# A change to a kernel

A Trainium2 kernel in raw Bass. Each change is traced through the code before it is run; then its result is given, and at the end why.

## The inputs

From the reference program:

~~~python
D_MODEL = 1024
BATCH = 1
SEQ = 512
DEPTH = 1
CTX_LEN = 256
GRID_W = 64
F_GROUPS = 4
F_GROUP_DIM = 128
F_DIM = F_GROUPS * F_GROUP_DIM
NQK_HEADS = 4
NV_HEADS = 8
DK = 128
DV = 128
QK_DIM = NQK_HEADS * DK
V_DIM = NV_HEADS * DV
QKV_DIM = 2 * QK_DIM + V_DIM
CONV_K = 3
CHUNK = 64
BETA_OFF = QKV_DIM
A_OFF = BETA_OFF + 2 * NV_HEADS
GDN_IN_COLS = A_OFF + 2 * NV_HEADS
Z_OFF = GDN_IN_COLS
F_OFF = Z_OFF + V_DIM
GA_OFF = F_OFF + F_DIM
GB_OFF = GA_OFF + D_MODEL
IN_COLS = GB_OFF + D_MODEL
N_EXPERTS = 32
TOP_K = 4
D_EXPERT = D_MODEL
SWIGLU_ALPHA = 1.702
SWIGLU_LIMIT = 7.0
MOE_BLOCK = 128
EPS = 1e-6
DEPTH_2 = 2
HEAD_DIM = 64
NA_HEADS = 4
SW_HEADS = 6
SW_KV_HEADS = 2
AX_HEADS = 6
AX_KV_HEADS = 2
MIX_WIDTH = (NA_HEADS + SW_HEADS + AX_HEADS) * HEAD_DIM
NA_WIN_ROWS = 8
NA_WIN_COLS = 16
SW_RADIUS = 128
BLOCK = 128
T5_BUCKETS = 32
T5_MAX_DIST = 128
ROPE_THETA = 10000.0
FFN_HIDDEN = ((8 * D_MODEL + 3 * 256 - 1) // (3 * 256)) * 256
IN_WIDTH = sum(IN_SPLITS)
def setup_inputs(seed=0):
    out = dict(first_inputs(seed))
    for name, value in second_inputs(seed + 1).items():
        if name != "x":
            out[name + "_2"] = value
    return out
def setup_inputs(seed=0):
    import zlib
    import numpy as np
    out = dict(_drawn_inputs(seed))
    spreads = {}
    factors = {'ctx': 8.0,
     'c_ctx': 8.0,
     'norm1_g': 3.558,
     'gdn_norm_g': 5.773,
     'b_router': 5.091,
     'b_gate': 8.0,
     'b_up': 8.0,
     'b_down': 8.0,
     'g_attn_2': 8.0,
     'rpb_na_2': 7.161,
     'sink_sw_2': 8.0,
     't5_table_2': 8.0,
     'gq_ax_2': 8.0,
     'gk_ax_2': 8.0,
     'g_group_2': 8.0,
     'g_ffn_2': 8.0,
     'g_final_2': 5.451}
    for name, (base, spread) in spreads.items():
        noise = np.random.default_rng([zlib.crc32(name.encode()), seed]).standard_normal(out[name].shape)
        drawn = base * np.exp(spread * noise) if base else spread * noise
        out[name] = __import__('jax').numpy.asarray(drawn.astype(out[name].dtype))
    for name, factor in factors.items():
        out[name] = (out[name] * factor).astype(out[name].dtype)
    return out
~~~

## The kernel

This version passes the check below. Parts that the changes do not touch are left out, as marked.

~~~python
from contextlib import ExitStack
import numpy as np
import concourse.bass as bass
from concourse import mybir
F32 = mybir.dt.float32
F32R = mybir.dt.float32r
I32 = mybir.dt.int32
U32 = mybir.dt.uint32
ACT = mybir.ActivationFunctionType
ALU = mybir.AluOpType
AX = mybir.AxisListType
P = 128
D = 1024
KD = D // P
SEQ = 512
NT = SEQ // P
CTX = 256
NC = CTX // P
GRID_W = 64
ROWS = SEQ // GRID_W
EPS = 1e-6
BANK = 512
NQK, NV, DH = 4, 8, 128
QKV = (2 * NQK + NV) * DH
# ... lines 25 to 27 left out
NG = 4
GA_OFF = F_OFF + NG * P
GB_OFF = GA_OFF + D
NE, TOPK = 32, 4
# ... lines 32 to 34 left out
LO_ROW = 32
LAYERS = 2
HD = 64
NA_H, SW_H, AX_H, KV_H = 4, 6, 6, 2
# ... lines 39 to 43 left out
LEVELS = 7
class Pair:
    def __init__(self, hi, lo):
        self.hi, self.lo = hi, lo
    def __getitem__(self, at):
        return Pair(self.hi[at], self.lo[at])
def pair(make, name, shape):
    return Pair(make(name + "_hi", shape, F32R), make(name + "_lo", shape, F32R))
def matmul3(nc, out, lhs, rhs, start, stop):
    nc.tensor.matmul(out, lhs.hi, rhs.hi, start=start, stop=False)
    nc.tensor.matmul(out, lhs.hi, rhs.lo, start=False, stop=False)
    return nc.tensor.matmul(out, lhs.lo, rhs.hi, start=False, stop=stop)
class Shared:
    pass
class Stage:
    def __init__(self, nc, name, sems, rings=(), pool_dma=()):
        self.nc, self.name, self.sems, self.rings, self.pool_dma = nc, name, sems, rings, pool_dma
    def __enter__(self):
        self.stack = ExitStack()
        self.handles = []
        def sem(label):
            h = self.nc.alloc_semaphore(f"{self.name}_{label}", num=FIRST_SEM + len(self.handles))
            self.handles.append(h)
            return h
        made = {label: sem(label) for label in self.sems}
        for ring, n in self.rings:
            made[ring] = [sem(f"{ring}{i}") for i in range(n)]
        for label, n in self.pool_dma:
            made[label] = [self.nc.alloc_semaphore(f"{self.name}_{label}{i}") for i in range(n)]
            if n == 1:
                made[label] = made[label][0]
        self.s = made
        return self
    def sb(self, name, shape, dtype=F32):
        return self.stack.enter_context(self.nc.sbuf_tensor(f"{self.name}_{name}", shape, dtype))
    def block(self):
        self.blk = self.stack.enter_context(ExitStack())
        return self.blk.enter_context(self.nc.Block())
    def __exit__(self, *exc):
        if exc[0] is not None:
            return False
        self.blk.close()
        self.nc.all_engine_barrier(sems_to_clear=range(FIRST_SEM, FIRST_SEM + len(self.handles)))
        for h in self.handles:
# ... lines 88 to 132 stand in the diff
                                                (I["b_mod_2"][0], I["g_attn_2"][0], I["g_ffn_2"][0]),
                                                (I["b_mod_2"][1], I["g_attn_2"][1], I["g_ffn_2"][1]))):
                pool.dma_start(g.bcol[:, i], bias.rearrange("(u p k) -> p u k", u=6, k=KD)).then_inc(s["norms"], 16)
                pool.dma_start(g.ng[:, i, 0, :], column(na)).then_inc(s["norms"], 16)
                pool.dma_start(g.ng[:, i, 1, :], column(nb)).then_inc(s["norms"], 16)
# ... lines 138 to 187 stand in the diff
            dve.wait_ge(s["colsb"], 1)
# ... lines 189 to 195 stand in the diff
    def __init__(self, nc, ctx):
        self.landed = [ctx.enter_context(nc.semaphore(f"ring{i}")) for i in range(RING)]
        self.base = 0
    def at(self, W):
        self.W = W
    def slot(self, n, src):
        v = self.W[:, (self.base + n) % RING, :]
        return v if len(src.shape) == 2 else v.rearrange("p (k n) -> p k n", n=src.shape[-1])
    def load(self, sp, n, src):
        sp.dma_start(self.slot(n, src), src).then_inc(self.landed[(self.base + n) % RING], 16)
    def wait(self, eng, n):
        eng.wait_ge(self.landed[(self.base + n) % RING], 16 * ((self.base + n) // RING + 1))
    def passed(self, stream):
        self.base += len(stream.sources)
class Stream:
    def __init__(self, pieces, mods=None, plan=None):
        self.sources, self.at, self.mod_at, self.mods = [], [], [], mods
        self.begun, self.pre = 0, 0
        for p, src in enumerate(pieces):
# ... lines 215 to 222 left out
    def mods_after(self, p):
        end = self.at[p + 1] if p + 1 < len(self.at) else len(self.sources)
        return [i for i, n in enumerate(self.mod_at) if self.at[p] < n < end]
    def feed(self, sp, ring, done, following):
        def load(n, src):
# ... lines 228 to 238 left out
    def begin(self, sp, ring):
        self.begun = min(RING, len(self.sources))
        for i in range(self.begun):
            ring.load(sp, i, self.sources[i])
# ... lines 243 to 258 left out
    t = pair(lambda n, shape, dtype: stack.enter_context(nc.sbuf_tensor(n, shape, dtype, side="right")), name, [P, 2, BANK])
# ... lines 260 to 264 left out
class ModUnits:
    sems = ["bred", "bout"]
    def __init__(self, nc, g, units):
# ... lines 268 to 270 left out
        steps = [2 if u in (2, 5) else 1 for _, u in units]
        self.before = [sum(steps[:i]) for i in range(len(steps) + 1)]
# ... lines 273 to 279 left out
    def accumulate(self, dve, ring, stream, i):
# ... lines 281 to 293 left out
            nc.vector.tensor_scalar(acc, piece, scalar, None, ALU.mult).then_inc(s["done"], 1)
        else:
            dve.wait_ge(s["done"], n - stream.pre)
            nc.vector.scalar_tensor_tensor(out=acc, in0=piece, scalar=scalar, in1=acc, op0=ALU.mult, op1=ALU.add).then_inc(s["done"], 1)
# ... lines 298 to 320 left out
    def finish(self, dve, q):
        nc, g, s = self.nc, self.g, self.s
        n, (m, u) = self.before[q], self.units[q]
        if u in (2, 5):
            for h in range(2):
                at = slice(h * BANK, (h + 1) * BANK)
                dve.wait_ge(s["bred"], n + h + 1)
                nc.vector.tensor_tensor(m.gate[:, u // 3, at], m.gate[:, u // 3, at], g.PS[:, 6 + h, :], ALU.add).then_inc(s["bout"], 1)
        else:
            col = m.modcol[:, u * KD:(u + 1) * KD, 0]
            dve.wait_ge(s["bred"], n + 1)
            nc.vector.tensor_tensor(col, g.PS[:, 6, 0:KD], m.bcol[:, u, :], ALU.add).then_inc(s["bout"], 1)
# ... lines 333 to 335 left out
def square_root(nc, g, act, t, junk, sem):
    nc.scalar.activation(junk, g.x[:, t, :], ACT.Square, accum_out=g.ss[:, t:t + 1]).then_inc(sem, 1)
    act.wait_ge(sem, t + 1)
    nc.scalar.activation(g.root[:, t:t + 1], g.ss[:, t:t + 1], ACT.Sqrt, bias=g.eps[:, 0:1], scale=1.0 / D)
def norm_stage(nc, g, name, src, tiles, gain, shift, dst, rows_out=None, begin=None, load=None, known=False, ahead=None, then=None):
    T = tiles * P
    F = 4
    split = isinstance(dst, Pair)
    with Stage(nc, name, ["sq", "rt", "rs", "xn", "tr", "full", "hia", "hid", "lo", "st", "ah"]) as st:
        s = st.s
        junk = st.sb("junk", [P, D])
        ss = st.sb("ss", [P, tiles])
        rt = g.root if known else st.sb("rt", [P, tiles])
        rs = st.sb("rs", [P, tiles])
        xn = st.sb("xn", [P, tiles, D])
        full = st.sb("full", [P, F, SEQ])
# ... lines 352 to 357 left out
        def _(act):
            def high(k):
                act.wait_ge(s["full"], k + 1)
                nc.scalar.copy(dst.hi[:, k, :], full[:, k % F, 0:T]).then_inc(s["hia"], 1)
# ... lines 362 to 380 left out
                nc.vector.reciprocal(rs[:, :], rt[:, 0:tiles]).then_inc(s["rs"], tiles)
# ... lines 382 to 386 left out
                nc.vector.tensor_scalar(xn[:, t, :], src[:, t, :], rs[:, t:t + 1], None, ALU.mult).then_inc(s["xn"], 1)
# ... lines 388 to 391 left out
                        nc.vector.tensor_copy(dst.hi[:, k, :], full[:, k % F, 0:T]).then_inc(s["hid"], 1)
# ... lines 393 to 395 left out
                    nc.vector.tensor_tensor(dst.lo[:, k, :], full[:, k % F, 0:T], dst.hi[:, k, :].bitcast(F32), ALU.subtract).then_inc(s["lo"], 1)
# ... lines 397 to 419 left out
                sp.wait_ge(s["st"], 16 * tiles)
# ... lines 421 to 434 left out
def linear_stage(nc, g, name, lhs, kc, tiles, nchunks, who, evac, stream, following=None, extra=None, after=None, residual=None, side=None,
                 banks=None, last_loads=None, first=None, ahead=None):
    RP = 4
    npc = kc // 2
    mods, ring = stream.mods, g.ring
    side = side or Side()
    banks = banks or (6 if mods else 8)
    with Stage(nc, name, ["piece", "mm", "hi", "done", "act", "dve", "ex", "after", "t", "sq", "ah"] + (mods.sems if mods else []) + side.sems) as st:
        s = st.s
        own, pre = int(first is not None), stream.pre
        WP = pair(st.sb, "WP", [P, RP - own, 2, BANK])
        if mods:
            mods.tiles(st, None)
        if residual is not None:
            tmp = st.sb("tmp", [P, 2, BANK])
            if residual.roots:
                junk = st.sb("junk", [P, D])
# ... lines 452 to 546 left out
                    nc.vector.tensor_tensor(w.lo, like(ring.slot(n, stream.sources[n]), w.hi), w.hi.bitcast(F32), ALU.subtract).then_inc(s["done"], 1)
# ... lines 548 to 585 left out
        self.nc, self.g, self.oT, self.gain = nc, g, oT, gain
# ... lines 587 to 612 left out
        self.nc, self.g, self.y, self.dst, self.end = nc, g, y, dst, pieces
# ... lines 614 to 627 left out
    def bank(self, n):
        return self.g.PS[:, (4, 5, 7)[n % 3], :].rearrange("p (k n) -> p k n", n=P)
# ... lines 630 to 640 left out
def qkv_stage(nc, g, I, uT, uTc, qkvT, scratch, W, taps):
    NM, R, RP, SL = QKV // P, 2, 3, 3
    NQ = 2 * NQK
# ... lines 644 to 646 left out
    T = CTX + SEQ
    HALF = T // 2
# ... lines 649 to 654 left out
        WP = pair(st.sb, "WP", [P, RP, KD, P])
# ... lines 656 to 663 left out
        at = 0
        def part(n, rows=P):
# ... lines 666 to 679 left out
        rt = part(HALF, 2 * NQ)
        rc = st.sb("rc", [2 * NQ, HALF])
        wv = I["w_in"][0].rearrange("(p k) n -> p k n", k=KD)
# ... lines 683 to 879 left out
            def scale(n):
                dve.wait_ge(s["bc"], n + 1)
                nc.vector.tensor_tensor(scaled(n), scaled(n), g.PS[:, scale_bank(n), 0:HALF], ALU.mult).then_inc(s["nrm"], 1)
# ... lines 883 to 966 left out
        T, B, Q, L1, X2, Pm = [st.sb(name, [P, 4, 4, P]) for name in ("T", "B", "Q", "L", "X", "Pm")]
# ... lines 968 to 985 left out
        def col(n, q, d, h, j=None):
# ... lines 987 to 1287 left out
def by_token_stage(nc, g, qkvT, uT, kept, sums):
    with Stage(nc, "bt", ["tr", "act", "dve"]) as st:
# ... lines 1290 to 1314 left out
        def _(act):
            for n in range(0, len(groups), 2):
                act.wait_ge(s["tr"], n + 1)
                nc.scalar.copy(place(n), g.PS[:, n % 8, :].rearrange("p (j n) -> p j n", n=P)).then_inc(s["act"], 1)
        @blk.vector
        def _(dve):
            for n in range(1, len(groups), 2):
                dve.wait_ge(s["tr"], n + 1)
                nc.vector.tensor_copy(place(n), g.PS[:, n % 8, :].rearrange("p (j n) -> p j n", n=P)).then_inc(s["dve"], 1)
HALF_SEQ, QUARTER = SEQ // 2, SEQ // 4
def fourier_stage(nc, g, w_in, dft_feat, dft_seq, uT, FT, following, o, rows):
    with Stage(nc, "fft", ["cs", "cl", "rows", "hi", "lo", "mm", "half", "sg", "zero", "fold", "g", "ga", "o", "oh", "sq", "ss", "rt", "rc"], [("w", NG)]) as st:
        s = st.s
        W = st.sb("W", [P, NG, KD, P])
        WP = pair(st.sb, "WP", [P, NG, KD, P])
        CS = st.sb("CS", [P, 2 * P])
        CL = st.sb("CL", [P, 4, HALF_SEQ])
        half = st.sb("half", [P, NG, HALF_SEQ])
        sg = st.sb("sg", [P, NG, 2, HALF_SEQ])
        middle = st.sb("middle", [P, NG, P])
        sq = st.sb("sq", [P, 2, NV, DH])
        ss = st.sb("ss", [P, NT, NV])
        rt = st.sb("rt", [P, NT, NV])
        rc = st.sb("rc", [P, NT, NV])
        flat = W[:, :, :, :].rearrange("p g k n -> p (g k n)")
        fold, G = [flat[:, n * NG * 4 * P:(n + 1) * NG * 4 * P].rearrange("p (g a n) -> p g a n", g=NG, a=4) for n in range(2)]
# ... lines 1341 to 1344 left out
        def _(sp):
            wv = w_in.rearrange("(p k) n -> p k n", k=KD)
            for gr in range(NG):
                sp.dma_start(W[:, gr], wv[:, :, F_OFF + gr * P:F_OFF + (gr + 1) * P]).then_inc(s["w"][gr], 16)
# ... lines 1349 to 1351 left out
            for dst, src in rows:
                sp.dma_start(dst, src).then_inc(s["rows"], 16)
            sp.wait_ge(s["rows"], 16 * len(rows))
        @blk.tensor
        def _(pe):
# ... lines 1357 to 1361 left out
            def features(gr):
                pe.wait_ge(s["fold"], gr + 1)
# ... lines 1364 to 1393 left out
        def _(act):
            def upper(gr):
                act.wait_ge(s["mm"], gr + 1)
                nc.scalar.copy(half[:, gr, :], g.PS[:, gr, HALF_SEQ:SEQ]).then_inc(s["half"], 1)
            def gather(gr):
                act.wait_ge(s["g"], gr + 1)
                nc.scalar.copy(G[:, gr], g.PS[:, 4 + gr, :].rearrange("p (a n) -> p a n", n=P)).then_inc(s["ga"], 1)
            def high(gr):
                act.wait_ge(s["o"], gr + 1)
                nc.scalar.copy(FT.hi[:, gr, :].rearrange("p (m e) -> p e m", e=2), g.PS[:, gr, :].rearrange("p (e m) -> p e m", e=2)).then_inc(s["oh"], 1)
            for gr in range(NG):
                act.wait_ge(s["w"][gr], 16)
                nc.scalar.copy(WP.hi[:, gr], W[:, gr]).then_inc(s["hi"], 1)
            for t in range(NT):
                if t >= 2:
                    act.wait_ge(s["ss"], t - 1)
                nc.scalar.activation(sq[:, t % 2], o[:, t], ACT.Square).then_inc(s["sq"], 1)
            act.wait_ge(s["ss"], NT)
            act.wait_ge(s["lo"], NG)
            nc.scalar.activation(rt[:, :, :], ss[:, :, :], ACT.Sqrt, bias=g.eps[:, 0:1], scale=1.0 / DH).then_inc(s["rt"], 1)
# ... lines 1414 to 1426 left out
        def _(dve):
            def folds(gr):
                dve.wait_ge(s["half"], gr + 1)
                nc.vector.tensor_tensor(sg[:, gr, 0, :], g.PS[:, gr, 0:HALF_SEQ], half[:, gr, :], ALU.add).then_inc(s["sg"], 1)
                nc.vector.tensor_tensor(sg[:, gr, 1, :], g.PS[:, gr, 0:HALF_SEQ], half[:, gr, :], ALU.subtract).then_inc(s["sg"], 1)
# ... lines 1432 to 1437 left out
                nc.vector.tensor_copy(fold[:, gr, 1, 0:1], sg[:, gr, 1, QUARTER:QUARTER + 1]).then_inc(s["fold"], 1)
# ... lines 1439 to 1442 left out
            for gr in range(NG):
                dve.wait_ge(s["hi"], gr + 1)
                nc.vector.tensor_tensor(WP.lo[:, gr], W[:, gr], WP.hi[:, gr].bitcast(F32), ALU.subtract).then_inc(s["lo"], 1)
            dve.wait_ge(s["lo"], NG)
            nc.vector.memset(fold[:, :, SUM_SIN, 0:1], 0.0).then_inc(s["zero"], 1)
            nc.vector.memset(middle[:, :, :], 0.0).then_inc(s["zero"], 1)
            for t in range(NT):
                dve.wait_ge(s["sq"], t + 1)
                nc.vector.reduce_sum(ss[:, t, :], sq[:, t % 2], AX.X).then_inc(s["ss"], 1)
            dve.wait_ge(s["rt"], 1)
            nc.vector.reciprocal(rc[:, :, :], rt[:, :, :]).then_inc(s["rc"], 1)
            dve.wait_ge(s["rc"], 1)
            dve.wait_ge(s["zero"], 2)
# ... lines 1456 to 1462 left out
def first_half(nc, g, I, C, scratch):
    def into(stack):
        return lambda name, shape, dtype=F32: stack.enter_context(nc.sbuf_tensor(name, shape, dtype))
    def halves(v, off=0):
        return [v[:, :, off + h * BANK:off + (h + 1) * BANK] for h in range(2)]
    def copy_out(dst):
        def out(e, c, t, bank):
            at = dst[:, t, c * BANK:(c + 1) * BANK]
            return nc.scalar.copy(at, bank) if e == "act" else nc.vector.tensor_copy(at, bank)
        return out
    win = I["w_in"][0]
    wv = win.rearrange("(p k) n -> p k n", k=KD)
    oacc = g.x[:, :, :].rearrange("p t (h n) -> p t h n", n=DH)
    with ExitStack() as big:
        base = nc.sbuf_base
        uT = pair(into(big), "uT", [P, KD, SEQ])
# ... lines 1479 to 1504 stand in the diff
            by_token_stage(nc, g, qkvT, uT, scratch.kept, scratch.sums)
            scan_stage(nc, g, qkvT, oacc, uT, scratch.kept, scratch.sums, scratch.ybuf)
        gy = into(big)("gy", [P, NT, D])
        gn = into(big)("gn", [P, 1])
        g.ring.at(into(big)("ringa", [P, RING, PIECE]))
        m1, m2 = g.mods[0], g.mods[1]
        ya = Stream(linear_pieces(halves(I["w_fourier_out"][0].rearrange("(k p) n -> p k n", p=P)), NG))
        zg = Stream(linear_pieces(halves(wv, Z_OFF) + halves(wv, GA_OFF) + halves(wv, GB_OFF), KD),
                    ModUnits(nc, g, [(m1, 2), (m1, 3), (m1, 4), (m1, 5), (m2, 0)]), evenly(5 * KD, 20))
        yb = Stream(linear_pieces(halves(I["w_gdn_out"][0].rearrange("(k p) n -> p k n", p=P)), KD),
                    ModUnits(nc, g, [(m2, 1)]), evenly(KD, 6))
        mo = Stream(linear_pieces(halves(I["w_merge_out"][0].rearrange("(p k) n -> p k n", k=KD)), KD),
                    ModUnits(nc, g, [(m2, 2)]), evenly(KD, 6))
        rows = [(gn[:, :], I["gdn_norm_g"].rearrange("o p -> p o"))] + \
               [(g.gates[:, 2 * i + j, :], b[0:1, (2 + 3 * j) * D:(3 + 3 * j) * D].to_broadcast([P, D]))
                for i, b in enumerate((I["b_mod"], I["b_mod_2"])) for j in range(2)]
        with ExitStack() as m3:
            FT = pair(into(m3), "FT", [P, NG, SEQ])
# ... lines 1523 to 1526 left out
        with ExitStack() as m4:
            gb = into(m4)("gb", [P, NT, D])
            oT = pair(into(m4), "oT", [P, NV, SEQ])
            with ExitStack() as m5:
                ga = into(m5)("ga", [P, 2, BANK])
                def gate_out(e, c, t, bank):
                    dst = ga[:, t % 2, :] if c < 4 else gb[:, t, (c % 2) * BANK:(c % 2 + 1) * BANK]
# ... lines 1534 to 1540 left out
                linear_stage(nc, g, "zg", lambda k, t: uT[:, k, t * P:(t + 1) * P], KD, NT, 6, lambda c, t: "act", gate_out, zg, yb, after=gated,
                             side=ScanColumns(nc, g, oT, gn[:, 0:1]), banks=4, first=first, ahead=first)
# ... lines 1543 to 1548 left out
def shape_tables():
    i = np.arange(P)
    ident = np.eye(P, dtype=np.float32)
    cum = np.stack([(i[:, None] <= i[None, :]), (i[:, None] >= i[None, :])], axis=1).astype(np.float32)
    lev = np.zeros((P, 2, LEVELS, P), np.float32)
# ... lines 1554 to 1559 left out
    selrow = np.zeros((2 * NV, 2 * NV, P), np.float32)
# ... lines 1561 to 1565 left out
    scale = 1.0 / np.sqrt(SEQ * P)
    even = 2 * np.pi * ((2 * i[:, None] * m[None, :]) % SEQ) / SEQ
    odd = 2 * np.pi * ((i[:, None] * (2 * m[None, :] + 1)) % SEQ) / SEQ
    turns = 1.0 - 2.0 * (m % 2)
# ... lines 1570 to 1573 left out
def common(nc, ctx, I):
    def sb(name, shape, dtype=F32):
        return ctx.enter_context(nc.sbuf_tensor(name, shape, dtype))
    g = Shared()
    g.PS = ctx.enter_context(nc.psum_tensor("PS", [P, 8, BANK], F32))
    g.cleared = ctx.enter_context(nc.semaphore("rows_cleared"))
    g.kept = ctx.enter_context(nc.semaphore("columns_kept"))
    g.tables = ctx.enter_context(nc.semaphore("tables_landed"))
    g.early = ctx.enter_context(nc.semaphore("qkv_begun"))
    g.ring = Ring(nc, ctx)
    g.x = sb("x_sb", [P, NT, D])
    g.ident = sb("ident", [P, P])
    g.ones = sb("ones", [P, P])
    g.eps = sb("eps", [P, 1])
    g.onecol = sb("onecol", [P, 1])
    g.modcol = sb("modcol", [P, 6 * KD, 2])
    g.gain = sb("gain", [P, 2, 2, KD])
    g.gates = sb("gates", [P, 4, D])
    g.silu = sb("silu", [P, 3, KD])
    g.ss = sb("ss", [P, NT])
    g.root = sb("root", [P, NT])
    g.bcol = sb("bcol", [P, 3, 6, KD])
    g.ng = sb("ng", [P, 3, 2, KD])
# ... lines 1597 to 1601 left out
        m.w, m.silu = w, g.silu[:, 2 * min(i, 1), :]
        m.bcol, m.ng = g.bcol[:, i], g.ng[:, i]
        m.modcol, m.gain, m.gate = (modcol2, gain2, g.gates[:, 2:4, :]) if i == 1 else (g.modcol, g.gain, g.gates[:, 0:2, :])
        g.mods.append(m)
    g.gate = g.mods[0].gate
    with Stage(nc, "c0", ["ld"]) as st:
        blk = st.block()
        @blk.sync
        def _(sp):
            sp.dma_start(g.ident[:, :], I["t_ident"]).then_inc(st.s["ld"], 16)
# ... lines 1612 to 1618 left out
def router_stage(nc, g, I, r, xrows, gain, shift):
    NS = NT * TOPK
    with Stage(nc, "rt", ["ldw", "ldc", "rs", "xn", "st", "tr", "ha", "hd", "mm", "lgT", "lt", "lg", "v8", "i8", "idf", "nv", "ex", "rc", "oh", "mask",
                          "pos", "nb", "sc", "dst", "pr", "sl", "slu", "int", "pf", "ob", "obt", "op", "tab", "cmp", "eid", "tre"]) as st:
        s = st.s
        rs = st.sb("rs", [P, NT])
        xn = st.sb("xn", [P, NT, D])
# ... lines 1626 to 1634 left out
        lg = st.sb("lg", [P, NT, NE])
# ... lines 1636 to 1645 left out
        end = st.sb("end", [P, NE])
# ... lines 1647 to 1659 left out
        def _(sp):
            sp.dma_start(wr[:, :, :], I["w_router"][0].rearrange("(p k) n -> p k n", k=KD)).then_inc(s["ldw"], 16)
            for dst, src in ((br[:, :], I["b_router"].rearrange("o n -> n o")), (strict[:, :], I["t_strict"]), (iota[:, :], I["t_iota"]),
                             (iotap[:, :], I["t_iotap"]), (tokid[:, :], I["t_tokid"])):
                sp.dma_start(dst, src).then_inc(s["ldc"], 16)
# ... lines 1665 to 1717 left out
                nc.vector.tensor_scalar(xn[:, t, :], g.x[:, t, :], rs[:, t:t + 1], None, ALU.mult).then_inc(s["xn"], 1)
# ... lines 1719 to 1724 left out
            nc.vector.tensor_copy(lg[:, :, :], g.PS[:, 1, 0:NT * NE].rearrange("p (t e) -> p t e", e=NE)).then_inc(s["lg"], 1)
# ... lines 1726 to 1788 left out
def experts_stage(nc, g, I, r, xrows, ybuf, gain, shift):
    RAW, RP, STEP = 6, 4, 12
    with Stage(nc, "ex", ["tx", "xf", "xh", "xT", "gm", "um", "sg", "h", "act", "ta", "ah", "aT", "y", "yst", "icp", "step",
                          "hi", "used", "brow", "bz", "bh", "bl", "sel"], [("w", RAW), ("lo", RP)], [("xg", 1)]) as st:
        s = st.s
        W = st.sb("W", [P, RAW, 2, D])
        WP = pair(st.sb, "WP", [P, RP, 2, D])
# ... lines 1796 to 1799 left out
        brow = st.sb("brow", [LO_ROW + 2, D])
# ... lines 1801 to 1812 left out
        tr = g.PS[:, 0:2, :].rearrange("p b (k n) -> p (b k) n", n=P)
# ... lines 1814 to 1818 left out
        def _(sp):
# ... lines 1820 to 1825 left out
            def bias(row, b, e):
# ... lines 1827 to 1999 left out
                nc.vector.tensor_tensor(WP.lo[:, c % RP], W[:, c % RAW], WP.hi[:, c % RP].bitcast(F32), ALU.subtract).then_inc(s["lo"][c % RP], 1)
# ... lines 2001 to 2059 left out
def combine_stage(nc, g, I, r, ybuf, gate, gain, shift, dst, begin, ahead):
    R, F, N, PK = 8, 4, NT * TOPK, TOPK // 2
# ... lines 2062 to 2072 left out
        junk = st.sb("junk", [P, D])
        ss = st.sb("ss", [P, 2, NT])
        rt = st.sb("rt", [P, 2, NT])
        rs = st.sb("rs", [P, 2, NT])
        xn = st.sb("xn", [P, NT, D])
        full = st.sb("full", [P, F, SEQ])
# ... lines 2079 to 2082 left out
        def column(k):
            return g.PS[:, (4 + k) % 8, :]
# ... lines 2085 to 2143 left out
            def high(k):
                act.wait_ge(s["full"], k + 1)
                nc.scalar.copy(dst.hi[:, k, :], full[:, k % F, :]).then_inc(s["hia"], 1)
# ... lines 2147 to 2184 left out
                nc.vector.tensor_tensor(g.x[:, t, :], g.x[:, t, :], acc[:, t % 2, :], ALU.add).then_inc(s["done"], 1)
# ... lines 2186 to 2194 left out
                    nc.vector.tensor_copy(dst.hi[:, k, :], full[:, k % F, :]).then_inc(s["hid"], 1)
# ... lines 2196 to 2198 left out
                nc.vector.tensor_tensor(dst.lo[:, k, :], full[:, k % F, :], dst.hi[:, k, :].bitcast(F32), ALU.subtract).then_inc(s["lo"], 1)
# ... lines 2200 to 2202 left out
        junk = st.sb("junk", [P, D])
        rs = st.sb("rs", [P, NT])
# ... lines 2205 to 2229 left out
    def sb(name, shape, dtype=F32):
        return right.enter_context(nc.sbuf_tensor(name, shape, dtype, side="right"))
# ... lines 2232 to 2238 left out
    gain, shift = g.gain[:, 1, 0, :], g.modcol[:, 3 * KD:4 * KD, 0]
# ... lines 2240 to 2247 left out
NDR = 2 * NA_WIN_R - 2
# ... lines 2249 to 2258 left out
        self.sq = st.sb("xsq", [P, 2, NH, HD])
        self.ss = st.sb("xss", [P, NT, NH])
        self.rt = st.sb("xrt", [P, NT, NH])
# ... lines 2262 to 2292 left out
    def tile(self, dve, t):
        nc, s, x, tmp, gg, NH = self.nc, self.s, self.x, self.tmp, self.gg, self.NH
        nc.vector.tensor_tensor(x[:, t], x[:, t], self.rc[:, t, :, None].to_broadcast([P, NH, HD]), ALU.mult).then_inc(s["xn"], 1)
        dve.wait_ge(s["xn"], t + 1)
        nc.vector.tensor_tensor(x[:, t, 0:AX_H], x[:, t, 0:AX_H], gg[:, 0:1, :].to_broadcast([P, AX_H, HD]), ALU.mult).then_inc(s["xgn"], 1)
        nc.vector.tensor_tensor(x[:, t, AX_H:], x[:, t, AX_H:], gg[:, 1:2, :].to_broadcast([P, KV_H, HD]), ALU.mult).then_inc(s["xgn"], 1)
        dve.wait_ge(s["xgn"], 2 * t + 2)
        if t:
            dve.wait_ge(s["xo"], 2 * t)
        v = x[:, t].rearrange("p h (a s d) -> p h a s d", a=2, s=2)
        x1, x2 = v[:, :, :, 0, :], v[:, :, :, 1, :]
        for a in range(2):
            co = self.cs[:, t, 0, a:a + 1, :].to_broadcast([P, NH, HD // 4])
            si = self.cs[:, t, 1, a:a + 1, :].to_broadcast([P, NH, HD // 4])
            nc.vector.tensor_tensor(tmp[:, 0, :, a, :], x1[:, :, a, :], co, ALU.mult)
            nc.vector.tensor_tensor(tmp[:, 1, :, a, :], x2[:, :, a, :], si, ALU.mult)
            nc.vector.tensor_tensor(tmp[:, 2, :, a, :], x2[:, :, a, :], co, ALU.mult)
            ins = nc.vector.tensor_tensor(tmp[:, 3, :, a, :], x1[:, :, a, :], si, ALU.mult)
        ins.then_inc(s["xr"], 1)
        dve.wait_ge(s["xr"], t + 1)
        nc.vector.tensor_tensor(x1, tmp[:, 0], tmp[:, 1], ALU.subtract).then_inc(s["xo"], 1)
        nc.vector.tensor_tensor(x2, tmp[:, 2], tmp[:, 3], ALU.add).then_inc(s["xo"], 1)
def load_tables(nc, g, sp, rep_dram, sw_dram):
    L = 2 * NA_WIN_R - 1
# ... lines 2317 to 2322 left out
HEADS = NA_H + SW_H + AX_H
# ... lines 2324 to 2349 left out
def attention_stage(nc, g, name, pj, qs, ks, vv, landed, mk, sk, small, gg, hT, following, first):
    N = HEADS * NT
    SLOT, AT = SEQ + 4, 4
    VN, VS, VA = 2 * NA_H * HD, SW_OFF + (SW_H + KV_H) * HD, AX_OFF + (AX_H + KV_H) * HD
    DUP = 6
    cols = []
# ... lines 2356 to 2358 left out
    C = len(cols)
# ... lines 2360 to 2386 left out
    with Stage(nc, name, ["two", "ct", "ch", "cl", "vh", "vl", "neg", "mk", "mp", "ah",
# ... lines 2388 to 2393 left out
        sc, rs = room.sc, room.rs
        den, rd, mn = room.den, room.rd, room.mn
        nk, zero = small
# ... lines 2397 to 2495 left out
                    nc.tensor.matmul(g.PS[:, 7, :], g.ones[:, :], squares(j), start=j == GROUPS[q][0], stop=j == GROUPS[q][1] - 1).then_inc(s["ss"], 1)
# ... lines 2497 to 2542 left out
        def _(dve):
# ... lines 2544 to 2561 left out
            for n in range(LAST):
                if n < N:
# ... lines 2564 to 2576 left out
                    else:
                        bias = zero[:, 0:1].to_broadcast([P, w])
# ... lines 2579 to 2611 left out
class LateGroup(Side):
# ... lines 2613 to 2616 left out
        self.cols = range(GROUPS[2][0], GROUPS[2][1])
    @staticmethod
    def room(pj):
        N, SLOT = HEADS * NT, SEQ + 4
# ... lines 2621 to 2626 left out
        r.rs = flat[:, 4 * SLOT + (PAIRS + 2) * SEQ:behind]
# ... lines 2628 to 2661 left out
    u, at = divmod(p, 7)
    return min(6 * KD, KD * u + min(KD, 2 * at + 2))
def ffn_up_stage(nc, g, name, hT, ha, stream, following, acc, first):
    RP = 3
    mods, ring = stream.mods, g.ring
    NB = 3 if mods else 4
    with Stage(nc, name, ["hi", "done", "gu", "sl", "ha", "hh", "hl"] + (mods.sems if mods else [])) as st:
        s = st.s
        pre, slot0 = stream.pre, first.view(stream.sources[0])
        WP = pair(st.sb, "WP", [P, RP - 1, KD, P])
# ... lines 2672 to 2722 left out
                            nc.vector.tensor_tensor(w.lo, ring.slot(n, stream.sources[n]), w.hi.bitcast(F32), ALU.subtract).then_inc(s["done"], 1)
# ... lines 2724 to 2735 left out
def ffn_down_stage(nc, g, name, ha, stream, following):
    RP, TAIL = 3, 2
    ring = g.ring
    with Stage(nc, name, ["hi", "done", "dn", "bank", "t", "t2", "sq"]) as st:
        s = st.s
        WP = pair(st.sb, "WP", [P, RP, D])
# ... lines 2742 to 2747 left out
        def _(pe):
# ... lines 2749 to 2754 left out
            for t in range(NT):
                for h in range(2):
# ... lines 2757 to 2761 left out
                    last.then_inc(s["bank"], 1)
        @blk.scalar
        def _(act):
            for m in range(MF):
# ... lines 2766 to 2768 left out
                nc.scalar.copy(WP.hi[:, m % RP], ring.slot(m, stream.sources[m])).then_inc(s["hi"], 1)
# ... lines 2770 to 2773 left out
        def _(dve):
            for m in range(MF):
                dve.wait_ge(s["hi"], m + 1)
                nc.vector.tensor_tensor(WP.lo[:, m % RP], ring.slot(m, stream.sources[m]), WP.hi[:, m % RP].bitcast(F32), ALU.subtract).then_inc(s["done"], 1)
            n = 0
            for t in range(NT):
                for h in range(2):
                    at = slice(h * BANK, (h + 1) * BANK)
                    dve.wait_ge(s["bank"], n + 1)
# ... lines 2783 to 2787 left out
                    nc.vector.tensor_tensor(g.x[:, t, at], g.x[:, t, at], tmp[:, (n - 1) % 2, :], ALU.add).then_inc(s["t2"], 1)
# ... lines 2789 to 2794 left out
    st = Shared()
    rest = ModUnits(nc, g, [(g.mods[1], u) for u in (3, 4, 5)]) if l == 0 else None
    wi = columns(I["w_in_2"][l].rearrange("(p k) n -> p k n", k=KD), IN2)
    st.pj = Stream(linear_pieces([wi[c] for c in PJ_ORDER], KD), rest, evenly(3 * KD, 13))
    st.wo = Stream(linear_pieces(columns(I["w_o_2"][l].rearrange("(k p) n -> p k n", p=P), D), KD))
    st.fu = Stream(ffn_up_pieces(I["w_gu_2"][l]), ModUnits(nc, g, [(following, u) for u in range(6)]) if following else None, one_by_one)
    st.fd = Stream(ffn_down_pieces(I["w_down_2"][l]))
    return st
def layer(nc, g, I, l, scratch, streams, r, right, firsts):
# ... lines 2804 to 2806 left out
    g.modcol, g.gain, g.gate = m.modcol, m.gain, m.gate
# ... lines 2808 to 2813 left out
    with ExitStack() as ctx:
        def sb(name, shape, stack=ctx):
            return stack.enter_context(nc.sbuf_tensor(named(name), shape, F32))
# ... lines 2817 to 2824 left out
        with ExitStack() as att:
            def part(name, shape, dtype):
                return att.enter_context(nc.sbuf_tensor(name, shape, dtype))
# ... lines 2828 to 2830 left out
            small = (sb("lnk", [P, SW_H], att), sb("lzero", [P, 1], att))
# ... lines 2832 to 2852 left out
            with nc.sbuf_tensor(named("lqs"), [P, HEADS, SEQ], F32R) as qs:
# ... lines 2854 to 2862 left out
def second_block(nc, g, I, scratch, out, r, right, firsts):
    with ExitStack() as ctx:
        g.ring.at(ctx.enter_context(nc.sbuf_tensor("ringb", [P, RING, PIECE], F32)))
# ... lines 2866 to 2870 left out
def more_tables():
# ... lines 2872 to 2891 left out
    rope = rope.reshape(NT, P, 2, 2, HD // 4).transpose(1, 0, 2, 3, 4).copy()
    return {"t_strict": strict, "t_iota": iota, "t_iotap": iotap, "t_tokid": tokid, "t_t5hot": hot, "t_t5mask": mask,
            "t_namask": namask, "t_rope": rope}
def build_program(nc, I, out):
    def dram(name, shape, dtype=F32):
        return nc.dram_tensor(name, shape, dtype, kind="Internal").ap()
    scratch = Shared()
    scratch.xrows = dram("s_xrows", (SEQ, D))
    scratch.ybuf = dram("s_ybuf", (NBLK * P, D))
    scratch.sums = dram("s_sums", (2 * NV, CTX + SEQ))
    scratch.kept = [dram(f"s_kept{half}", (P, KD, SEQ)) for half in range(2)]
    scratch.rb = dram("s_rb", (SW_H, RB))
    scratch.rbrep = dram("s_rbrep", (P, SW_H * RB))
    scratch.pad = [dram(f"s_pad{l}", (NA_H * (2 * NA_WIN_R - 1), P)) for l in range(LAYERS)]
    scratch.padrep = [dram(f"s_padrep{l}", (GRID_W, NA_H * (2 * NA_WIN_R - 1) * P)) for l in range(LAYERS)]
    with ExitStack() as ctx:
# ... lines 2908 to 2914 stand in the diff
        r = moe(nc, g, I, scratch, right)
        second_block(nc, g, I, scratch, out[0], r, right, firsts)
_INS = ["x", "c", "ctx", "c_ctx", "w_mod", "b_mod", "norm1_g", "norm2_g", "w_in", "conv_w", "a_log", "dt_bias", "gdn_norm_g",
        "w_fourier_out", "w_gdn_out", "w_merge_out", "w_router", "b_router", "w_gate", "b_gate", "w_up", "b_up", "w_down", "b_down",
        "final_norm_g", "c_2", "w_mod_2", "b_mod_2", "g_attn_2", "w_in_2", "rpb_na_2", "sink_sw_2", "t5_table_2", "gq_ax_2", "gk_ax_2",
        "g_group_2", "w_o_2", "g_ffn_2", "w_gu_2", "w_down_2", "g_final_2"]
def kernel(**inputs):
    import numpy as _np
    import concourse.bacc as _bacc
    from concourse import mybir as _mybir
    from concourse.bass_utils import run_bass_kernel_spmd as _run
    nc = _bacc.Bacc("TRN2", target_bir_lowering=False, num_devices=1)
    arrays = {name: _np.ascontiguousarray(inputs[name]) for name in _INS}
    arrays.update(shape_tables())
    arrays.update(more_tables())
    arrays = {f"in_{k}": v for k, v in arrays.items()}
    I = {k[3:]: nc.dram_tensor(k, v.shape, _mybir.dt.from_np(v.dtype), kind="ExternalInput").ap() for k, v in arrays.items()}
    out = nc.dram_tensor("out_0", (1, SEQ, D), _mybir.dt.float32, kind="ExternalOutput").ap()
# ... lines 2933 to 2935 left out
~~~

## The check

Each version is built for the chip and then run in the instruction-level simulator with its race detector on. The run must end, and the outputs must be finite and agree with the reference within bounds. A version can fail by a data race, a semaphore race, a deadlock, NaN or inf, wrong values, a read of memory that it has not written, or a refusal by the build. The simulator fills memory that was never written with NaN and refuses most reads of bytes that still belong to an earlier tile. The race detector takes semaphore waits and drains, with what follows from them, as order. Queue order serves between TensorE's matmuls and transposes, except in the row-tile case below; on another engine it does not order a compute instruction's write after an earlier compute instruction's read, whatever the distance. It also counts as data races, when nothing orders them, two engines on one PSUM bank and 32-partition quadrant, reads included; two matmuls from different row tiles of one tiling mode into one bank and quadrant; and two Pool instructions in which different Q7 cores both read or both write the same 16 partitions, the cores being counted from each operand's start partition. A wait on an engine's compute instruction covers its earlier compute instructions. Most reads of SBUF or PSUM bytes last written under another tensor's name are refused, padding included.

## Change 1, to the kernel above

~~~diff
--- before.py
+++ after.py
@@ -88,45 +88,58 @@
             self.nc.release_semaphore(h)
         self.stack.close()
         return False
-def mod_stage(nc, g, I, C):
-    R, RAW, RP = 2, 5, 3
-    HK = KD // 2
+def front_stage(nc, g, I, C, uT, uTc, begin):
+    R, RAW, RP, HK, F = 2, 8, 4, 2, 4
+    PER = KD // HK
     n = 2 * D // BANK
+    N = PER * n
+    PLAN = [("w", 0), ("w", 1), ("x", 0), ("x", 1), ("w", 2), ("x", 2), ("x", 3), ("w", 3), ("c", 0), ("c", 1)] + [("w", i) for i in range(4, N)]
+    TILES = NT + NC
+    EARLY = 5
     w_mod, b_mod = I["w_mod"][0], I["b_mod"][0]
-    with Stage(nc, "m1", ["small", "silu", "shi", "slo", "fold", "cols", "colsa", "colsb", "free", "done", "hi", "lo", "zero", "x"], [("w", RAW)], [("norms", 1)]) as st:
+    with Stage(nc, "fr", ["small", "brow", "silu", "shi", "slo", "colsa", "colsb", "gain", "free", "done", "hi", "lo", "zero", "end", "sq", "rt", "rs", "xn",
+                          "cols", "tr", "full", "hia", "hid", "flo"], [("w", RAW), ("x", TILES)], [("norms", 1)]) as st:
         s = st.s
         cT = st.sb("cT", [P, 3, KD])
         s4 = st.sb("s4", [P, 4, KD], F32R)
-        fold = st.sb("fold", [4, 1])
         brow = st.sb("brow", [4, 2 * D])
         mrow = st.sb("mrow", [4, 2 * D])
         W = st.sb("W", [P, RAW, HK, BANK])
         WP = pair(st.sb, "WP", [P, RP, HK, BANK])
+        junk = st.sb("junk", [P, D])
+        ss = st.sb("ss", [P, TILES])
+        rt = st.sb("rt", [P, TILES])
+        rs = st.sb("rs", [P, TILES])
+        full = st.sb("full", [P, F, SEQ])
         wv = w_mod.rearrange("(p k) n -> p k n", k=KD)
+        steps = [(uT, k, SEQ, 0) for k in range(KD)] + [(uTc, k, CTX, 1) for k in range(KD)]
         blk = st.block()
         def column(v):
             return v.rearrange("(p k) -> p k", k=KD)
+        def tile(kind, i):
+            return (NT + i, C[:, i, :]) if kind == "c" else (i, g.x[:, i, :])
+        def bank(q):
+            k = q % KD
+            return g.PS[:, 2 + k if k < EARLY else (0, 1, 7)[k - EARLY], 0:steps[q][2]]
         @blk.sync
         def _(sp):
-            def half(i):
-                c, h = divmod(i, 2)
-                sp.dma_start(W[:, i % RAW], wv[:, h * HK:(h + 1) * HK, c * BANK:(c + 1) * BANK]).then_inc(s["w"][i % RAW], 16)
-            half(0)
-            for j, c in enumerate((I["c"][0], I["c_ctx"], I["c_2"][0])):
-                sp.dma_start(cT[:, j, :], column(c)).then_inc(s["small"], 16)
-            half(1)
-            half(2)
-            sp.wait_ge(s["zero"], 1)
-            sp.dma_start(brow[0:2, :], b_mod.rearrange("(a n) -> a n", a=1)[:, 0:2 * D].to_broadcast([2, 2 * D])).then_inc(s["small"], 16)
-            half(3)
-            half(4)
-            for i in range(RAW, 2 * n):
-                sp.wait_ge(s["lo"], i - RAW + 1)
-                half(i)
-            sp.dma_start(C[:, :, :], I["ctx"][0].rearrange("(t p) d -> p t d", p=P)).then_inc(s["x"], 16)
-            sp.dma_start(g.x[:, :, :], I["x"][0].rearrange("(t p) d -> p t d", p=P)).then_inc(s["x"], 16)
-            sp.dma_start(g.lev[:, :, 0:LEVELS, :], I["t_levels"]).then_inc(s["x"], 16)
-            sp.wait_ge(s["x"], 16 * 3)
+            for kind, i in PLAN:
+                if kind == "w":
+                    if i >= RAW:
+                        sp.wait_ge(s["lo"], i - RAW + 1)
+                    c, h = divmod(i, PER)
+                    sp.dma_start(W[:, i % RAW], wv[:, h * HK:(h + 1) * HK, c * BANK:(c + 1) * BANK]).then_inc(s["w"][i % RAW], 16)
+                else:
+                    q, to = tile(kind, i)
+                    src = I["ctx" if kind == "c" else "x"][0].rearrange("(t p) d -> p t d", p=P)
+                    sp.dma_start(to, src[:, i, :]).then_inc(s["x"][q], 16)
+                if (kind, i) == ("w", 2):
+                    sp.wait_ge(s["zero"], 1)
+                    sp.dma_start(brow[0:2, :], b_mod.rearrange("(a n) -> a n", a=1)[:, 0:2 * D].to_broadcast([2, 2 * D])).then_inc(s["brow"], 16)
+            begin(sp)
+            sp.dma_start(g.cum[:, :, :], I["t_cum"]).then_inc(s["end"], 16)
+            sp.dma_start(g.lev[:, :, 0:LEVELS, :], I["t_levels"]).then_inc(s["end"], 16)
+            sp.wait_ge(s["end"], 32)
         @blk.gpsimd
         def _(pool):
             for i, (bias, na, nb) in enumerate(((b_mod, I["norm1_g"][0], I["norm2_g"][0]),
@@ -138,50 +151,110 @@
             pool.wait_ge(s["norms"], 9 * 16)
         @blk.scalar
         def _(act):
-            act.wait_ge(s["small"], 4 * 16)
+            def square(q, src):
+                act.wait_ge(s["x"][q], 16)
+                if q:
+                    act.wait_ge(s["sq"], q)
+                nc.scalar.activation(junk[:, :], src, ACT.Square, accum_out=ss[:, q:q + 1]).then_inc(s["sq"], 1)
+                act.wait_ge(s["sq"], q + 1)
+                nc.scalar.activation(rt[:, q:q + 1], ss[:, q:q + 1], ACT.Sqrt, bias=g.eps[:, 0:1], scale=1.0 / D).then_inc(s["rt"], 1)
+            def high(q):
+                dst, k, T, v = steps[q]
+                act.wait_ge(s["full"], q + 1)
+                nc.scalar.copy(dst.hi[:, k, :], full[:, q % F, 0:T]).then_inc(s["hia"], 1)
+            for j, c in enumerate((I["c"][0], I["c_ctx"], I["c_2"][0])):
+                act.dma_start(cT[:, j, :], column(c)).then_inc(s["small"], 16)
+            act.wait_ge(s["small"], 3 * 16)
             nc.scalar.activation(g.silu[:, :, :], cT[:, :, :], ACT.Silu).then_inc(s["silu"], 1)
             act.wait_ge(s["silu"], 1)
             nc.scalar.copy(s4[:, 0:2, :], g.silu[:, 0:2, :]).then_inc(s["shi"], 1)
-            for i in range(2 * n):
-                act.wait_ge(s["w"][i % RAW], 16 * (i // RAW + 1))
-                if i >= RP:
-                    act.wait_ge(s["done"], i - RP + 1)
-                nc.scalar.copy(WP.hi[:, i % RP], W[:, i % RAW]).then_inc(s["hi"], 1)
+            for kind, i in PLAN:
+                if kind == "w":
+                    act.wait_ge(s["w"][i % RAW], 16 * (i // RAW + 1))
+                    if i >= RP:
+                        act.wait_ge(s["done"], i - RP + 1)
+                    nc.scalar.copy(WP.hi[:, i % RP], W[:, i % RAW]).then_inc(s["hi"], 1)
+                else:
+                    square(*tile(kind, i))
+            act.wait_ge(s["gain"], 2)
+            for q, (dst, k, T, v) in enumerate(steps):
+                act.wait_ge(s["tr"], q + 1)
+                if q >= F:
+                    act.wait_ge(s["flo"], q - F + 1)
+                nc.scalar.activation(full[:, q % F, 0:T], bank(q), ACT.Identity, scale=g.gain[:, 0, v, k:k + 1],
+                                     bias=g.modcol[:, k, v:v + 1]).then_inc(s["full"], 1)
+                if q % 2:
+                    high(q - 1)
         @blk.tensor
         def _(pe):
+            def turns(t, ks):
+                for k in ks:
+                    last = nc.tensor.transpose(bank(k)[:, t * P:(t + 1) * P], g.x[:, t, k::KD], g.ident[:, :])
+                return last
             pe.wait_ge(s["slo"], 1)
-            for i in range(2 * n):
-                c, h = divmod(i, 2)
-                pe.wait_ge(s["lo"], i + 1)
-                if c >= R and h == 0:
-                    pe.wait_ge(s["free"], c - R + 1)
-                for k in range(HK):
-                    for part in (WP.hi, WP.lo):
-                        last = nc.tensor.matmul(g.PS[0:4, c % R, :], s4[:, :, h * HK + k], part[:, i % RP, k, :],
-                                                start=h == 0 and k == 0 and part is WP.hi, stop=h == 1 and k == HK - 1 and part is WP.lo)
-                last.then_inc(s["done"], 1)
-            for u in range(2):
-                pe.wait_ge(s["free"], 2 * u + 2)
-                for k in range(KD):
-                    col = (u * KD + k) * 4
-                    last = nc.tensor.transpose(g.PS[:, 4, col:col + 4], mrow[:, u * D + k:(u + 1) * D:KD], g.ident[0:4, 0:4])
-                last.then_inc(s["cols"], 1)
+            for kind, i in PLAN:
+                if kind == "x":
+                    pe.wait_ge(s["xn"], i + 1)
+                    last = turns(i, range(EARLY))
+                    if i == NT - 1:
+                        last.then_inc(s["tr"], EARLY)
+                if kind == "w":
+                    c, h = divmod(i, PER)
+                    pe.wait_ge(s["lo"], i + 1)
+                    if c >= R and h == 0:
+                        pe.wait_ge(s["free"], c - R + 1)
+                    for k in range(HK):
+                        for part in (WP.hi, WP.lo):
+                            last = nc.tensor.matmul(g.PS[0:4, c % R, :], s4[:, :, h * HK + k], part[:, i % RP, k, :],
+                                                    start=h == 0 and k == 0 and part is WP.hi, stop=h == PER - 1 and k == HK - 1 and part is WP.lo)
+                    last.then_inc(s["done"], 1)
+                    if i == N - 3:
+                        pe.wait_ge(s["free"], 2)
+                        for k in range(KD):
+                            nc.tensor.transpose(g.PS[:, 7, 4 * k:4 * k + 4], mrow[:, k:D:KD], g.ident[0:4, 0:4])
+            pe.wait_ge(s["free"], n)
+            for k in range(KD):
+                last = nc.tensor.transpose(g.PS[:, 7, 4 * (KD + k):4 * (KD + k) + 4], mrow[:, D + k:2 * D:KD], g.ident[0:4, 0:4])
+            last.then_inc(s["cols"], 1)
+            for q in range(EARLY, KD):
+                if q == KD - 1:
+                    pe.wait_ge(s["colsb"], 1)
+                for t in range(NT):
+                    last = turns(t, [q])
+                last.then_inc(s["tr"], 1)
+            pe.wait_ge(s["xn"], TILES)
+            for q in range(KD, 2 * KD):
+                pe.wait_ge(s["full"], q - KD + 1)
+                for t in range(NC):
+                    last = nc.tensor.transpose(bank(q)[:, t * P:(t + 1) * P], C[:, t, q - KD::KD], g.ident[:, :])
+                last.then_inc(s["tr"], 1)
         @blk.vector
         def _(dve):
+            def scale(q, src):
+                dve.wait_ge(s["rt"], q + 1)
+                nc.vector.reciprocal(rs[:, q:q + 1], rt[:, q:q + 1]).then_inc(s["rs"], 1)
+                dve.wait_ge(s["rs"], q + 1)
+                nc.vector.tensor_scalar(src, src, rs[:, q:q + 1], None, ALU.mult).then_inc(s["xn"], 1)
+            def out(c):
+                dve.wait_ge(s["done"], PER * (c + 1))
+                if c == 0:
+                    dve.wait_ge(s["brow"], 16)
+                at = slice(c * BANK, (c + 1) * BANK)
+                nc.vector.tensor_tensor(mrow[:, at], g.PS[0:4, c % R, :], brow[:, at], ALU.add).then_inc(s["free"], 1)
             nc.vector.memset(brow[:, :], 0.0).then_inc(s["zero"], 1)
             dve.wait_ge(s["shi"], 1)
             nc.vector.tensor_tensor(s4[:, 2:4, :], g.silu[:, 0:2, :], s4[:, 0:2, :].bitcast(F32), ALU.subtract).then_inc(s["slo"], 1)
-            for i in range(2 * n + 1):
-                if i < 2 * n:
-                    dve.wait_ge(s["hi"], i + 1)
-                    nc.vector.tensor_tensor(WP.lo[:, i % RP], W[:, i % RAW], WP.hi[:, i % RP].bitcast(F32), ALU.subtract).then_inc(s["lo"], 1)
-                if i and i % 2 == 0:
-                    c = i // 2 - 1
-                    dve.wait_ge(s["done"], i)
-                    at = slice(c * BANK, (c + 1) * BANK)
-                    nc.vector.tensor_tensor(mrow[:, at], g.PS[0:4, c % R, :], brow[:, at], ALU.add).then_inc(s["free"], 1)
-            dve.wait_ge(s["cols"], 2)
-            col4 = g.PS[:, 4, 0:2 * KD * 4].rearrange("p (c v) -> p c v", v=4)
+            for kind, i in PLAN:
+                if kind != "w":
+                    scale(*tile(kind, i))
+                    continue
+                dve.wait_ge(s["hi"], i + 1)
+                nc.vector.tensor_tensor(WP.lo[:, i % RP], W[:, i % RAW], WP.hi[:, i % RP].bitcast(F32), ALU.subtract).then_inc(s["lo"], 1)
+                if i > PER and i % PER == 1:
+                    out(i // PER - 1)
+            out(n - 1)
+            dve.wait_ge(s["cols"], 1)
+            col4 = g.PS[:, 7, 0:2 * KD * 4].rearrange("p (c v) -> p c v", v=4)
             nc.vector.tensor_copy(g.modcol[:, 0:2 * KD, :], col4[:, :, 0:2]).then_inc(s["colsa"], 1)
             dve.wait_ge(s["colsa"], 1)
             nc.vector.tensor_tensor(g.modcol[:, 0:2 * KD, :], g.modcol[:, 0:2 * KD, :], col4[:, :, 2:4], ALU.add).then_inc(s["colsb"], 1)
@@ -189,7 +262,15 @@
             dve.wait_ge(s["norms"], 9 * 16)
             for v in range(2):
                 nc.vector.scalar_tensor_tensor(out=g.gain[:, 0, v, :], in0=g.modcol[:, KD:2 * KD, v], scalar=1.0,
-                                               in1=g.ng[:, 0, 0, :], op0=ALU.add, op1=ALU.mult)
+                                               in1=g.ng[:, 0, 0, :], op0=ALU.add, op1=ALU.mult).then_inc(s["gain"], 1)
+            for q, (dst, k, T, v) in enumerate(steps):
+                if q % 2:
+                    dve.wait_ge(s["full"], q + 1)
+                    nc.vector.tensor_copy(dst.hi[:, k, :], full[:, q % F, 0:T]).then_inc(s["hid"], 1)
+                    dve.wait_ge(s["hid"], q // 2 + 1)
+                else:
+                    dve.wait_ge(s["hia"], q // 2 + 1)
+                nc.vector.tensor_tensor(dst.lo[:, k, :], full[:, q % F, 0:T], dst.hi[:, k, :].bitcast(F32), ALU.subtract).then_inc(s["flo"], 1)
 RING = 6
 PIECE = D
 class Ring:
@@ -1479,26 +1560,25 @@
         uT.base = base
         with ExitStack() as mid:
             sb = into(mid)
-            g.cum = sb("cum", [P, 2, P])
-            g.cols = sb("cols", [P, 5, NC + NT, 2 * NV])
-            g.lg = sb("lg", [P, NC + NT, 2 * NV])
-            g.gcT = sb("gcT", [2 * NV, CTX + SEQ])
-            g.selrow = sb("selrow", [2 * NV, 2 * NV, P])
-            qkvT = sb("qkvT", [P, QKV // P, CTX + SEQ])
             with ExitStack() as m2:
-                uTc = pair(into(m2), "uTc", [P, KD, CTX])
-                W = into(m2)("qkv_W", [P, 2, KD, 2 * P])
-                taps = into(m2)("qkv_taps", [72, 2, P])
+                def aside(name, shape, dtype=F32):
+                    return m2.enter_context(nc.sbuf_tensor(name, shape, dtype, side="right"))
+                uTc = pair(aside, "uTc", [P, KD, CTX])
+                W = aside("qkv_W", [P, 2, KD, 2 * P])
+                taps = aside("qkv_taps", [72, 2, P])
                 tv = I["conv_w"][0].rearrange("a b (m p) -> (a b m) p", p=P)
-                early = Shared()
-                def begin_qkv(sp, ring):
+                def begin_qkv(sp):
                     for j in range(2):
                         sp.dma_start(taps[:, j, :], tv[72 * j:72 * j + 72, :]).then_inc(g.early, 16)
                     for c in range(2):
                         sp.dma_start(W[:, c], wv[:, :, c * 2 * P:(c + 1) * 2 * P]).then_inc(g.early, 16)
-                early.begin = begin_qkv
-                norm_stage(nc, g, "nc", C, NC, g.gain[:, 0, 1, :], g.modcol[:, 0:KD, 1], uTc, begin=early, load=(g.cum[:, :, :], I["t_cum"]))
-                norm_stage(nc, g, "nx", g.x, NT, g.gain[:, 0, 0, :], g.modcol[:, 0:KD, 0], uT)
+                g.cum = sb("cum", [P, 2, P])
+                front_stage(nc, g, I, C, uT, uTc, begin_qkv)
+                g.cols = sb("cols", [P, 5, NC + NT, 2 * NV])
+                g.lg = sb("lg", [P, NC + NT, 2 * NV])
+                g.gcT = sb("gcT", [2 * NV, CTX + SEQ])
+                g.selrow = sb("selrow", [2 * NV, 2 * NV, P])
+                qkvT = sb("qkvT", [P, QKV // P, CTX + SEQ])
                 qkv_stage(nc, g, I, uT, uTc, qkvT, scratch, W, taps)
             g.S = sb("S", [P, 2 * NV, DH])
             g.ktok = sb("ktok", [P, NC + NT, NQK, P])
@@ -2908,7 +2988,6 @@
         g = common(nc, ctx, I)
         C = g.gates[:, 0:NC, :]
         g.lev = g.gates[:, 2:4, :].rearrange("p d (l n) -> p d l n", n=P)
-        mod_stage(nc, g, I, C)
         first_half(nc, g, I, C, scratch)
         firsts, right = ctx.enter_context(ExitStack()), ctx.enter_context(ExitStack())
         g.first = first_tile(nc, firsts, "firstb")
~~~

### Trace

1. The hunks in order.
- Hunk 1: `mod_stage` becomes `front_stage`. It has `RAW=8`, `RP=4`, `HK=2`, `PER=4`, `n=4`, `N=16`, new tiles `junk`, `ss`, `rt`, `rs`, `full`, rings `w` (8) and `x` (6), a rewritten sync block, and banks given by `bank(q)`.
- Hunk 2: the scalar, tensor and vector bodies. Banks 0 and 1 take modulation rows, 2 to 6 early x columns, 7 the modulation columns. `g.x` and `C` are scaled in place.
- Hunk 3: `gain` gains an increment, and the hi/lo output loop is added.
- Hunk 4: `uTc`, `W`, `taps` move to the right side; `g.cols` through `qkvT` are allocated after the stage; both `norm_stage` calls go.
- Hunk 5: the `mod_stage` call goes.

2. Weight ring. Sync waits `lo >= i-RAW+1`: i=8 waits 1, i=15 waits 8. `lo` i follows `hi` i, so both readers of the raw slot are finished. Scalar waits `w[i%8] >= 16*(i//8+1)`: 16 for i=0..7, 32 for 8..15, with one transfer per slot in flight. `WP.hi` slot i%4 waits `done >= i-3`: i=4 waits 1, i=15 waits 12. Vector writes `WP.lo` after `hi >= i+1`, which inherits that wait. No slot is overwritten early.

3. Can PLAN deadlock? The order is w0 w1 x0 x1 w2 x2 x3 w3 c0 c1 w4..w15. Vector calls `out(0)` after i=5 (`done >= 4`), `out(1)` after 9 (8), `out(2)` after 13 (12), then `out(3)` (16). Tensor waits `free >= 1` at i=8, 2 at i=12, and 2 again at i=13. Scalar at i=8 needs `done` 5. Each wait looks to an earlier entry of the same plan, and sync depends only on `zero` and `lo`. There is no cycle.

4. Modulation inputs. `cT` arrives by three scalar-queue transfers, waited at 48. `s4[:,0:2]` is ordered by `shi` and the low rows by `slo`. `brow` is cleared, `zero` lets the bias DMA go, and `out(0)` waits `brow >= 16`; rows 2 and 3 are ordered by the same chain. Chunk c uses `h*HK+k` from 0 to 7, start only at h=0,k=0,hi, stop at h=3,k=1,lo. The sums match the old ones.

5. Do transposes between the pieces of a group break its accumulation? x0 falls between w1 and w2 of chunk 0. It writes banks 2 to 6, while the group is in bank 0. The Trainium skill's page on PSUM limits a first-matmul clear to its own bank and quadrants, so bank 0's bits stand. At i=13 the transposes go to bank 7, while chunk 3 is in bank 1. The suspicion closes.

6. In-place scaling. `square(q)` waits `x[q] >= 16`, then `sq >= q` protects `junk`, and `sq >= q+1` protects `ss`. Vector waits `rt >= q+1`, so the Square read of `g.x` is over before the write. It then waits `rs >= q+1`. Values run q=0..3 for x and 4,5 for C, in one order on every engine. Tensor waits `xn >= i+1`, and `xn >= 6` before C.
Is the raw x lost to a later user? `oacc` is a view over `g.x`, handed to `scan_stage` as its output, so the next stages already gave up raw x there. `C` lies in `g.gates[:,0:2]`, reloaded from `b_mod` later. The bodies of the stages between are left out.

7. Modulation columns. At i=13 tensor has `free >= 2`, so `mrow[:,0:1024]` is complete; `out(2)` meanwhile writes columns 1024 to 1535, which are disjoint. After `free >= 4` the other eight transposes go to bank 7 columns 32 to 63, then `cols` becomes 1. Both vector reads of bank 7 finish by `colsb`. Tensor waits `colsb >= 1` before q=7 reuses bank 7. Banks 0 and 1, for q=5 and 6, are free because `free >= 4` covers the last read.

8. The `tr` count. x3's last transpose adds 5; q=5,6,7 bring 6,7,8; q=8..15 bring 16. Scalar waits q+1, so q=0 waits 1 and is met at 5. One wait on that last transpose covers x0 to x2 as well. For q=8 tensor waits `full >= 1`, the read of bank 2; q=13 waits 6 (bank 0); q=15 waits 8 (bank 7). No PSUM bank has two engines at once: vector no longer reads PSUM when scalar starts, since `gain >= 2` follows `colsb`.

9. The output loop. q=0: scalar writes full slot 0. q=1: slot 1, then `high(0)` waits `full >= 1`, `hia` 1. Vector q=0 waits `hia >= 1`, `flo` 1; q=1 waits `full >= 2`, copies, waits `hid >= 1`, `flo` 2. Scalar q=4 waits `flo >= 1`, q=7 waits 4, q=15 waits 12. `high(14)` runs at q=15 and gives `hia` 8, which vector's q=14 needs. Even slots were read by scalar too; `flo` comes after `hia`, so that write after read is ordered. No deadlock.
The values are `x*gain+shift`, with columns `k::KD` matching the `(p k)` layout of `w_in`. Step v=1 for `uTc` reads 256 columns.

10. `g.modcol` and `g.gain` reach scalar through `gain >= 2`; `colsb` and `norms` precede it on vector. `g.ident` is used earlier than before, but the old stage used it with no wait of its own, so the earlier stage and its barrier order it. `g.eps` is set outside the printed lines, and the removed norms used it.

11. Removed work. `g.cum` was loaded by the norm and is now loaded here; with `g.lev` it makes `end` 32, which is waited. `g.early` still gets four increments of 16. All cleared DMA semaphores have been waited to their full counts.

12. Space. The stage holds about 92 KiB: 32 for `W`, 32 for `WP`, 16 for `brow` and `mrow`, 4 for `junk`, 8 for `full`. Right side and `cum`: 16+16+1+1 = 34. `uT` takes 32. Common is about 36 plus small omitted tensors. The sum is near 195 KiB, under about 208. The qkv stage keeps the same set of tensors as before, and its left-side order is unchanged. Right-side `W` touches no live left tile.

13. Semaphores: 24 plus 14 makes 38 from `FIRST_SEM`, against 36 in the router stage. The constant is in an omitted line.

14. Weighing: no printed line fails. The riskiest new access is q=7 writing bank 7 after the modulation columns, closed by `pe.wait_ge(s["colsb"], 1)`; next is the in-place scaling, closed by `rt`. What remains is the unseen users of raw x and the semaphore range. The forecast is a pass.

Verdict before the run: it passes the check (chance of passing: 84 in 100).

### Result

The version passed the check. It also gave the right result on a Trainium2 chip.

## Why change 1 passed

A near version failed with a data race:

~~~text
PsumBankConflict: PSUM bank conflict (core 0): Activation READ(PS) and the earlier PE WRITE(PS) both use PSUM bank 2, partitions 0-31, and nothing orders them: the earlier instruction is PE instruction #116 and engine Activation is only synchronized with PE instructions through #114.
Prior Instruction I-426 :  PE Matmult out=[dt.float32@PS_set+1408:[[4096, 128], [1, 128]]] in=[dt.float32@ident_set:[[128, 128], [1, 128]], dt.float32@gates_set+1025:[[4096, 128], [8, 128]]] start_tensor_calc=True stop_tensor_calc=True is_transpose=True tile_size=(128, 128) tile_position=(0, 0)  update:S[fr_tr]++1
[cut]
~~~

From that version to this one:

~~~diff
--- before.py
+++ after.py
@@ -120,7 +120,6 @@
             return (NT + i, C[:, i, :]) if kind == "c" else (i, g.x[:, i, :])
         def bank(q):
-            if q < KD:
-                return g.PS[:, 2 + q if q < EARLY else (0, 1, 7)[q - EARLY], :]
-            return g.PS[:, 2 + (q - KD) // 2, (q % 2) * CTX:(q % 2 + 1) * CTX]
+            k = q % KD
+            return g.PS[:, 2 + k if k < EARLY else (0, 1, 7)[k - EARLY], 0:steps[q][2]]
         @blk.sync
         def _(sp):
@@ -226,7 +225,5 @@
             pe.wait_ge(s["xn"], TILES)
             for q in range(KD, 2 * KD):
-                b = (q - KD) // 2
-                if q % 2 == 0:
-                    pe.wait_ge(s["full"], b + 1)
+                pe.wait_ge(s["full"], q - KD + 1)
                 for t in range(NC):
                     last = nc.tensor.transpose(bank(q)[:, t * P:(t + 1) * P], C[:, t, q - KD::KD], g.ident[:, :])
~~~

The easiest place to break is the context output. Scalar reads column q out of PSUM while TensorE already transposes column q+1. Scalar's `act.wait_ge(s["tr"], q + 1)` covers TensorE only through column q, so the next column must lie in another bank. `bank(q)` uses `k = q % KD`, which puts q=8 in bank 2, q=9 in bank 3, and so on to q=12 in bank 6, then q=13, q=14 and q=15 in banks 0, 1 and 7. Reuse is held by `pe.wait_ge(s["full"], q - KD + 1)`: q=9 waits for 2, so scalar's read of q=1 out of bank 3 is over.

The near version packed two context columns into each bank with `2 + (q - KD) // 2`, and waited on `full` only for even q. The transpose named, I-426, writes `PS_set+1408`, which is 1024 + 256 + 128: bank 2, second half, tile 1. Its source `gates_set+1025` is tile 1, column 1 of `C`, so q=9. Activation was synchronized only through #114, the last of q=8's two transposes, while #116 is q=9's last. The read is likely that of q=8.

The rule that two engines on one PSUM bank and quadrant need an order, even at disjoint columns, is in the message, the stated check and the Trainium skill's PSUM page.

The trace in hindsight. The forecast was right. Step 8 decided it: it ties q=8, q=13 and q=15 to `full` values 1, 6 and 8 and to banks 2, 0 and 7. Its reason for "No PSUM bank has two engines at once" speaks only of vector against scalar. It leaves unsaid that neighbouring context columns lie in different banks, the very point on which the near version failed, and step 14 ranks q=7 as the riskiest access instead. Steps 6, 10 and 13 leaned on left-out lines: later users of raw x, the setting of `g.eps`, and the semaphore range for 38 handles. The simulator pass and the right result on the chip settle those three for this program.

To carry over. When a PSUM result is handed over column by column while TensorE goes on, check that the next column lies in another bank, or that its write waits for the reader. Disjoint columns of one bank do not suffice.
